# A change to a kernel

A Trainium2 kernel in raw Bass. Each change is traced through the code before it is run; then its result is given, and at the end why.

## The inputs

From the reference program:

~~~python
D_MODEL = 1024
BATCH = 1
SEQ = 256
DEPTH = 2
CHUNK = 64
Q_BLOCK = 128
MEM_LEN = 256
GMLP_BLOCK = 128
A_GROUPS = 4
A_CH = 128
A_WIDTH = A_GROUPS * A_CH
B_HEADS = 4
B_HEAD_DIM = 128
B_WIDTH = B_HEADS * B_HEAD_DIM
C_HEADS = 4
C_QK_DIM = 64
C_V_DIM = 2 * C_QK_DIM
C_WIDTH = C_HEADS * C_V_DIM
D_GROUPS = 8
D_WIDTH = 512
CONV_W = 3
EVEN_IN = 2 * A_WIDTH + 3 * B_WIDTH + B_HEADS
ODD_IN = 2 * (2 * C_HEADS * C_QK_DIM) + C_WIDTH + 3 * D_WIDTH
EVEN_MIX = A_WIDTH + B_WIDTH
ODD_MIX = C_WIDTH + D_WIDTH
M_HEADS = 4
M_HEAD_DIM = D_MODEL // M_HEADS
D_FF = 2816
N_EXPERTS = 8
TOP_K = 2
D_FF_EXPERT = 3584
REL_BUCKETS = 32
REL_MAX_DIST = 128
EPS = 1e-6
N_EVEN = (DEPTH + 1) // 2
N_ODD = DEPTH // 2
HEAD_DIM = 128
RET_HEADS = D_MODEL // (2 * HEAD_DIM)
RET_DK = HEAD_DIM
RET_DV = HEAD_DIM
HGRN_HEADS = D_MODEL // (2 * HEAD_DIM)
HGRN_DK = HEAD_DIM
HGRN_DV = HEAD_DIM
RET_WIDTH = RET_HEADS * RET_DV
HGRN_WIDTH = HGRN_HEADS * HGRN_DV
RET_QK_W = RET_HEADS * RET_DK
def setup_inputs(seed=0):
    out = dict(first_inputs(seed))
    for name, value in second_inputs(seed + 1).items():
        if name != "x":
            out[name + "_2"] = value
    return out
def setup_inputs(seed=0):
    import zlib
    import numpy as np
    out = dict(_drawn_inputs(seed))
    spreads = {}
    factors = {'norm_mem_q': 3.057,
     'norm_mem_kv': 3.335,
     'diff_lambda_q1': 5.048,
     'ret_norm_w_2': 8.0,
     'hgrn_norm_w_2': 8.0,
     'hgrn_lb_logits_2': 8.0,
     'norm1_w_2': 5.809,
     'norm2_w_2': 6.62,
     'ada_b_2': 3.301,
     'conv_b_2': 34.26,
     'final_norm_w_2': 7.366}
    for name, (base, spread) in spreads.items():
        noise = np.random.default_rng([zlib.crc32(name.encode()), seed]).standard_normal(out[name].shape)
        drawn = base * np.exp(spread * noise) if base else spread * noise
        out[name] = __import__('jax').numpy.asarray(drawn.astype(out[name].dtype))
    for name, factor in factors.items():
        out[name] = (out[name] * factor).astype(out[name].dtype)
    return out
~~~

## The kernel

This version passes the check below. Parts that the changes do not touch are left out, as marked.

~~~python
from contextlib import ExitStack
import math
import numpy as np
import concourse.bass as bass
from concourse import mybir
ACT = mybir.ActivationFunctionType
ALU = mybir.AluOpType
F32 = mybir.dt.float32
F32R = mybir.dt.float32r
I32 = mybir.dt.int32
AX = mybir.AxisListType
P = 128
D = 1024
KB = D // P
S = 256
NT = S // P
CHUNK = 64
H = 4
EPS = 1e-6
D_FF = 2816
FB = D_FF // P
NE = 8
FE = 3584
FBE = FE // P
CAP = 128
PASSES = -(-S // CAP)
# ... lines 27 to 32 stand in the diff
LN_SPLIT = 2.0 ** 63
# ... lines 34 to 54 left out
def unit_table():
# ... lines 56 to 67 left out
    def ffn(i, gate, up, dn, l):
# ... lines 69 to 87 left out
    before = len(units)
# ... lines 89 to 150 left out
        self.at = {}
        self.turn = {}
    def plan(self, key, n, banks=range(8)):
        for i in range(n):
            b = banks[self.turn.get(banks, 0) % len(banks)]
            self.turn[banks] = self.turn.get(banks, 0) + 1
            self.at[key, i] = (b, self.uses[b])
            self.uses[b] += 1
    def bank(self, key, i=0):
        return self.at[key, i][0]
    def wait_free(self, eng, key, i=0):
        b, n = self.at[key, i]
        if n:
            eng.wait_ge(self.free[b], n)
    def wait_full(self, eng, key, i=0):
        b, n = self.at[key, i]
        eng.wait_ge(self.full[b], n + 1)
    def wait_drained(self, eng, key, i=0):
        b, n = self.at[key, i]
        eng.wait_ge(self.free[b], n + 1)
    def filled(self, ins, key, i=0):
        ins.then_inc(self.full[self.at[key, i][0]], 1)
    def drained(self, ins, key, i=0):
        ins.then_inc(self.free[self.at[key, i][0]], 1)
def build(nc, w, out):
    ctx = ExitStack()
    with ctx:
# ... lines 178 to 190 left out
        xT = sb("xT", [P, KB, S])
# ... lines 192 to 195 left out
        Z, Z_r = sb_both("Z", [P, 11 * 1024])
        flog = sb("flog", [H, S])
        sg = sb("sg", [P, 2, S])
# ... lines 199 to 201 left out
        modc = sb("modc", [P, 96])
# ... lines 203 to 205 left out
        bank = [ctx.enter_context(nc.psum_tensor(f"bank{i}", [P, 512], F32)) for i in range(8)]
# ... lines 207 to 210 left out
        def col(name, i, n=1):
            o = COLS[name][0] + i
            return cols[:, o:o + n]
# ... lines 214 to 217 left out
        def zs(i, n=1):
            return Z[:, i * 1024:(i + n) * 1024]
        def fm(ap, nb=4):
            return ap.rearrange("p (b s) -> p b s", b=nb)
        tcur = [0]
        def tny(n):
            a = tiny[:, tcur[0]:tcur[0] + n]
            tcur[0] += n
            return a
# ... lines 227 to 233 left out
        gA = tny(8)
# ... lines 235 to 241 left out
        den = tny(2)
        early_root = tny(1)
# ... lines 244 to 249 stand in the diff
        w_full = [sem(f"w_full{i}") for i in range(MSLOT)]
# ... lines 251 to 267 left out
        PER = dict(sq=8, sqa=1, rc=1, hrc=1, xn=8, xh=8, xl=0, mh=8, ml=8, fa=1, fb=1, fc=1, wf=1, wfh=1, vsq=1, vss=1, vrm=1, vn=1, ya=4, ws0=1,
# ... lines 269 to 275 stand in the diff
            inst -= sum(i < inst for i in ABSENT.get(name, ()))
            eng.wait_ge(sems[name], PER[name] * inst + k)
        SPLIT = {k: i for i, k in enumerate(("f", "f.out", "m0.q", "m0.out", "ffn0", "o", "o.out", "m1.q", "m1.out", "b0",
                                             "b0.out", "ffn1", "b1", "b1.out", "ffn2"))}
        low_base, n = {}, 0
        for key in SPLIT:
# ... lines 282 to 310 left out
        quarters, first_quarter, release, wu_count = [], {}, [], 0
        for nm, j in units:
# ... lines 313 to 315 left out
            last_down = nm.endswith(".d") and j == FB // 4
            for q in range(2 if last_down else 4):
# ... lines 318 to 323 stand in the diff
                    release.append((nm, 2 * j + 1))
                elif nm.endswith(".gu") or nm.endswith(".d") or nm in TOKEN_MAJOR:
                    wu_count += 1
                    release.append(("wu", wu_count))
# ... lines 328 to 334 stand in the diff
        for k, n in (("f.q", 4), ("f.f", 1), ("f.k", 4), ("line", 1), ("f.S", 4), ("nrm1", 1), ("f.v", 2), ("f.u", 2), ("spread1", 1), ("f.u2", 2),
                     ("f.vv", 2), ("f.pT", 4), ("f.gm", 4), ("f.pv", 4), ("f.res", 8)):
# ... lines 337 to 339 left out
        def plan_mem(l, i):
            for k, n in ((f"m{l}.k", 4), (f"nrm{i}", 1), (f"m{l}.k4", 4), (f"spread{i}", 1),
                         (f"m{l}.q", 8), (f"m{l}.S", 4), (f"m{l}.v", 4),
                         (f"m{l}.pT", 4), (f"m{l}.pv", 4), (f"m{l}.res", 8)):
# ... lines 344 to 360 stand in the diff
        for k, n in (("rl", 1), ("nrm6", 1), ("hm", 4), ("rp", 1)):
            G.plan(k, n)
        for k in ("nrm8", "turn8", "spread8"):
# ... lines 364 to 370 stand in the diff
                G.plan(f"b{l}.lv{lv}", 2, LO)
            for k, n in ((f"b{l}.lvx", 1), (f"b{l}.rpv", 2), (f"b{l}.hpv", 2), (f"b{l}.res", 4)):
# ... lines 373 to 377 left out
            for n in range(2):
# ... lines 379 to 385 stand in the diff
        xnf = xn[:, :, :].rearrange("p b s -> p (b s)")
        mhf = mhat[:, :, :].rearrange("p b s -> p (b s)")
        h_raw = Z[:, FB * S:2 * FB * S].rearrange("p (f s) -> p f s", f=FB)
        h_hi = Z_r[:, 0:FB * S].rearrange("p (f s) -> p f s", f=FB)
        h_lo = Z_r[:, FB * S:2 * FB * S].rearrange("p (f s) -> p f s", f=FB)
# ... lines 391 to 396 stand in the diff
        HE_hi, HE_lo = (Z_r[:, at + i * FBE * CAP:at + (i + 1) * FBE * CAP] for i in range(2))
# ... lines 398 to 426 left out
                eng.wait_ge(sems["wu"], n)
# ... lines 428 to 438 left out
        def gcol(i):
            return {0: lambda kb: col("norm_mix", kb), 1: lambda kb: ones[:, 0:1], 2: lambda kb: col("norm_mem_q", kb),
                    3: lambda kb: col("norm_ffn", kb), 4: lambda kb: col("norm_mix", 8 + kb),
                    5: lambda kb: col("norm_mem_q", 8 + kb), 6: lambda kb: col("norm_ffn", 8 + kb),
                    8: lambda kb: gain78[:, kb:kb + 1], 12: lambda kb: col("final2", kb)}.get(
                i, lambda kb: gA[:, kb:kb + 1])
# ... lines 445 to 536 left out
        def _(pe):
# ... lines 538 to 541 left out
            def weights(nm, j, q):
                Q = first_quarter[nm, j] + q
                pe.wait_ge(sems["wlo"], Q + 1)
                return wh(Q), raw(Q, ring_r)
            def used(mm, nm, j, q):
                key, n = release[first_quarter[nm, j] + q]
                if key == "wu":
                    mm.then_inc(sems["wu"], 1)
            def block_products(dst, hi, lo, x_hi, x_lo, have_hi, have_lo, order=range(KB)):
# ... lines 551 to 555 left out
                for n, kb in enumerate(order):
# ... lines 557 to 563 stand in the diff
                    for n in range(2):
                        hi, lo = ws[n]
# ... lines 566 to 576 stand in the diff
            def split_ready(inst):
# ... lines 578 to 592 stand in the diff
                    hi, lo = weights(nm, j, m)
                    G.wait_free(pe, key, i)
                    have_hi, have_lo = have if m == 0 else (ready, ready)
                    G.filled(block_products(bank[G.bank(key, i)][:, 0:S], hi, lo, x_hi, x_lo, have_hi, have_lo, order),
                             key, i)
            def proj_in_two(nm, key, have, order, between):
                have_hi, have_lo = have
                for half in range(2):
                    for m in range(4):
# ... lines 602 to 605 left out
                        dst = bank[G.bank(key, m)][:, 0:S]
# ... lines 607 to 618 left out
            def proj_t(nm, j, x_hi=xh, x_lo=xl, between=None):
                for q in range(4):
# ... lines 621 to 623 left out
                    for k in range(2):
                        kb = 2 * q + k
                        c = slice(k * 512, (k + 1) * 512)
                        for t in range(NT):
# ... lines 628 to 630 left out
                            dst = bank[G.bank(nm, 2 * j + t)][:, :]
# ... lines 632 to 635 left out
            def keep_busy(key, n):
                for _ in range(n):
                    pe.matmul(bank[G.bank(key)][:, 0:S], ident, const[:, 0:S], start=True, stop=True)
# ... lines 639 to 646 stand in the diff
                        W(pe, "sq", i, kb + 1)
                    for t in range(NT):
                        mm = pe.matmul(bank[G.bank(key)][:, t:t + 1], sqb(i, kb)[:, t * P:(t + 1) * P], ones[:, 0:1],
                                       start=(n == 0 and t == 0), stop=(kb == KB - 1), skip_group_check=True)
                G.filled(mm, key)
# ... lines 652 to 667 stand in the diff
            def head_norm_sums(i, sq):
# ... lines 669 to 695 left out
            def pv(i, h, v):
# ... lines 697 to 699 left out
                for kt in range(2):
                    mm = pe.matmul(bank[G.bank(key, h)][:, 0:S], v(kt), pT[:, h, kt, :],
# ... lines 702 to 719 stand in the diff
                            if g == 0:
# ... lines 721 to 725 left out
                def out_products(d, f, hi, lo):
                    dst = bank[G.bank(key, d // 2)][:, (d % 2) * S:(d % 2 + 1) * S]
# ... lines 728 to 753 left out
            dst = bank[G.bank("f.f")][:, 0:S]
# ... lines 755 to 803 left out
            def mem_attention(l, ni, smi, pvi):
# ... lines 805 to 841 left out
                have = (lambda kb: W(pe, "xh", SPLIT[f"m{l}.out"], kb + 1),
                        lambda kb: G.wait_drained(pe, f"m{l}.pv", kb // 2))
                for j in range(2):
# ... lines 845 to 852 stand in the diff
                G.wait_free(pe, "o.bm", h)
# ... lines 854 to 1011 left out
            for g in range(4):
                if g % 2 == 0:
                    pe.wait_ge(M1["ylo"], 2 * NE + 1 + g // 2)
                for k in range(2):
                    d = 2 * g + k
                    dst = bank[LAST_BANK[g]][:, k * S:(k + 1) * S]
# ... lines 1018 to 1039 left out
                               quad[:, 2 + t:3 + t].to_broadcast([P, P]), ident, start=True, stop=True)
            G.filled(mm, "spread8")
# ... lines 1042 to 1051 stand in the diff
                for i in range(4):
# ... lines 1053 to 1134 left out
        def _(act):
            at = [0]
            def prep(n=1):
                for Q in range(at[0], at[0] + n):
                    nm, j, q = quarters[Q]
                    if Q < 2:
                        act.wait_ge(first_in[Q], 16)
                    elif q == 0 or Q == 2:
                        wait_unit(act, unit_no[nm, j])
                    if Q_MOE <= Q < Q_MOE + 4:
                        act.wait_ge(M1["used"], 4 * NU * NE)
                    elif Q >= 4:
                        wait_quarter_used(act, Q - 4)
                    act.activation(wh(Q), raw(Q), ACT.Copy).then_inc(sems["whi"], 1)
                at[0] += n
            def squares(i, src=xT, kbs=range(KB)):
                for kb in kbs:
                    wait_src(act, i, kb)
                    act.activation(sqb(i, kb), src[:, kb, :], ACT.Square).then_inc(sems["sq"], 1)
            def root(i):
                key = f"nrm{i}"
# ... lines 1156 to 1161 stand in the diff
                sqrt_table()
                squares(i)
                root(i)
            def split_x(i, base=None, kbs=range(KB)):
                for kb in kbs:
# ... lines 1167 to 1171 left out
                    ins.then_inc(sems["xh"], 1)
            def split_rows(src, b0, ready):
                for b in range(4):
                    ready(b)
                    act.activation(XH[:, b0 + b, :], fm(src)[:, b, :], ACT.Copy).then_inc(sems["xh"], 1)
# ... lines 1177 to 1180 left out
            def evac(key, i, dst, func=ACT.Copy, scale=1.0, width=S, off=0):
                G.wait_full(act, key, i)
                G.drained(act.activation(dst, bank[G.bank(key, i)][:, off:off + width], func, scale=scale), key, i)
# ... lines 1184 to 1224 left out
            act.activation(f2, f2, ACT.Ln, bias=1.0).then_inc(sems["fb"], 1)
# ... lines 1226 to 1249 left out
                act.activation(XH[:, 4 + h, :], bank[G.bank("f.pv", h)][:, 0:S], ACT.Copy).then_inc(sems["xh"], 1)
# ... lines 1251 to 1253 left out
            act.activation(lbc[:, 0:8], lbc[:, 0:8], ACT.Exp).then_inc(sems["lb2"], 1)
# ... lines 1255 to 1257 left out
            def mem_attention(l, ni, smi, pvi):
# ... lines 1259 to 1279 left out
                for h in range(H):
                    G.wait_full(act, f"m{l}.pv", h)
                    act.activation(XH[:, 2 * h:2 * h + 2, :].rearrange("p a b -> p (a b)"),
                                   bank[G.bank(f"m{l}.pv", h)][:, :], ACT.Copy).then_inc(sems["xh"], 2)
# ... lines 1284 to 1297 stand in the diff
                    G.wait_drained(act, f"ffn{i}.gu{fb // 2}", fb % 2)
                    act.activation(h_hi[:, fb, :], h_raw[:, fb, :], ACT.Copy).then_inc(sems["hh"], 1)
                def gated(fb):
                    W(act, "cv1", l, fb + 1)
                    if fb >= 2:
                        G.wait_drained(act, f"ffn{i}.gu{fb // 2 - 1}", fb % 2)
                    act.activation(sg[:, fb % 2, :], cv[:, fb % 2, :], ACT.Silu).then_inc(sems["cv2"], 1)
# ... lines 1305 to 1322 stand in the diff
                        if fb:
# ... lines 1324 to 1332 left out
            act.wait_ge(c_in, 16)
# ... lines 1334 to 1347 stand in the diff
                exps(2, True, [h])
# ... lines 1349 to 1383 left out
                .then_inc(sems["rt"], 1)
# ... lines 1385 to 1430 left out
            for l in range(2):
                if l == 0:
# ... lines 1433 to 1436 left out
                    G.drained(act.activation(sums8[:, :], bank[G.bank("nrm8")][0:2, 0:S], ACT.Copy), "nrm8")
# ... lines 1438 to 1450 stand in the diff
                act.activation(T10, z, ACT.Exp, scale=-1.0).then_inc(sems["z0"], 1)
                link(act, act.activation(T9, z, ACT.Abs), "ac")
                link(act, act.activation(T9, T9, ACT.Exp, scale=-1.0), "ac")
                act.activation(zs(8), z, ACT.Sigmoid, scale=-1.0).then_inc(sems["kk"], 1)
# ... lines 1455 to 1498 left out
        def _(dve):
            def dlink(ins):
                link(dve, ins, "dc")
            at = [0]
            waiting = [(l, j, m) for nm, j in units if nm.startswith("ada") for l in [int(nm[3])] for m in range(4)]
            def modulation():
                l, j, m = waiting.pop(0)
# ... lines 1506 to 1511 left out
                ins = dve.scalar_tensor_tensor(out=prod, in0=prod, scalar=1.0, in1=c_act[:, :], op0=ALU.mult, op1=ALU.mult,
                                               accum_out=modc[:, o:o + 1])
# ... lines 1514 to 1519 stand in the diff
            def low(n=1, rows=True):
                for Q in range(at[0], at[0] + n):
                    nm, j, q = quarters[Q]
                    dve.wait_ge(sems["whi"], Q + 1)
                    dve.tensor_tensor(raw(Q, ring_r), raw(Q), wh(Q).bitcast(F32), ALU.subtract).then_inc(sems["wlo"], 1)
                    if rows and waiting and unit_no[f"ada{waiting[0][0]}", waiting[0][1]] < unit_no[nm, j]:
                        modulation()
                at[0] += n
            def add_squares(i, kbs):
                for kb in kbs:
                    W(dve, "sq", i, kb + 1)
                    ins = dve.tensor_tensor(sqb(i, 0), sqb(i, 0), sqb(i, kb), ALU.add)
# ... lines 1532 to 1534 left out
                        dlink(ins)
# ... lines 1536 to 1549 stand in the diff
            def norm(i, src=xT, dst=xn):
                norm_column(i)
                norm_apply(i, src, dst)
            def x_low(inst, base=None):
                for kb in range(KB):
                    W(dve, "xh", SPLIT[inst], kb + 1)
                    hi = XH[:, kb, :].bitcast(F32)
                    if base is None:
                        ins = dve.tensor_tensor(xn_r[:, kb, :], xn[:, kb, :], hi, ALU.subtract)
# ... lines 1559 to 1562 left out
                    ins.then_inc(sems["xl"], 1)
# ... lines 1564 to 1567 left out
                        .then_inc(sems["xl"], 1)
# ... lines 1569 to 1574 left out
            def evac(key, i, dst, width=S):
                G.wait_full(dve, key, i)
                G.drained(dve.tensor_copy(dst, bank[G.bank(key, i)][:, 0:width]), key, i)
# ... lines 1578 to 1685 left out
            dve.tensor_tensor(lbc[:, 4:8], l1, lbc[:, 8:12], ALU.subtract).then_inc(sems["lb1"], 1)
# ... lines 1687 to 1709 left out
            def mem_attention(l, ni, smi, pvi):
# ... lines 1711 to 1728 left out
                for h in range(H):
                    W(dve, "xh", SPLIT[f"m{l}.out"], 2 * h + 2)
                    G.drained(dve.tensor_tensor(xn_r[:, 2 * h:2 * h + 2, :].rearrange("p a b -> p (a b)"),
                                                bank[G.bank(f"m{l}.pv", h)][:, :],
                                                XH[:, 2 * h:2 * h + 2, :].rearrange("p a b -> p (a b)").bitcast(F32),
# ... lines 1734 to 1739 stand in the diff
                        add_squares(3 + 3 * l, [m - 1] if m == 5 else [5, 6])
                    if m < 4 or (l == 0 and m < 7):
                        low(rows=m < 4)
                    if l == 1:
# ... lines 1744 to 1753 stand in the diff
                    key, f = f"ffn{i}.gu{fb // 2}", fb % 2
                    if i == 0:
# ... lines 1756 to 1763 stand in the diff
                        .then_inc(sems["hl"], 1)
                for fb in range(FB):
                    f = fb % 2
                    low()
                    if i == 0:
                        hidden(fb)
                        low()
# ... lines 1771 to 1777 stand in the diff
                        in1=cv[:, f, 1:S], op0=ALU.mult, op1=ALU.add))
                    dve.scalar_tensor_tensor(
                        out=cv[:, f, 2:S], in0=a[:, 0:S - 2], scalar=col("conv_w2", 3 * l * FB + fb),
                        in1=cv[:, f, 2:S], op0=ALU.mult, op1=ALU.add).then_inc(sems["cv1"], 1)
# ... lines 1782 to 1786 left out
                if i:
                    hidden(FB - 1)
                    hidden_low(FB - 2)
# ... lines 1790 to 1795 stand in the diff
                    b = bank[G.bank(key, g)]
                    if gate is None:
                        ins = dve.tensor_tensor(xT[:, 2 * g:2 * g + 2, :], b[:, :].rearrange("p (a s) -> p a s", a=2),
                                                xT[:, 2 * g:2 * g + 2, :], ALU.add)
                    else:
                        for k in range(2):
                            m = 2 * g + k
                            ins = dve.scalar_tensor_tensor(out=xT[:, m, :], in0=b[:, k * S:(k + 1) * S],
                                                           scalar=modc[:, gate + m:gate + m + 1], in1=xT[:, m, :],
                                                           op0=ALU.mult, op1=ALU.add)
# ... lines 1806 to 1814 stand in the diff
            low(4)
# ... lines 1816 to 1819 left out
            for h in range(H):
                G.wait_full(dve, "o.bm", h)
                b = bank[G.bank("o.bm", h)]
                dve.tensor_tensor(BM[:, h, 0, 0:P], b[:, P:S], cst("chunk_mask")[:, P:2 * P], ALU.add)
                G.drained(dve.tensor_tensor(BM[:, h, 1, :], b[:, 0:S], cst("chunk_mask"), ALU.add), "o.bm", h)
            for h in range(H):
                G.wait_drained(dve, "o.bm", h)
# ... lines 1827 to 1896 left out
            dlink(dve.tensor_tensor(gA, gA, col("norm1", 0, 8), ALU.mult))
# ... lines 1898 to 1921 left out
            dve.memset(tiny[:, 255:256], 0.0).then_inc(sems["r2"], 1)
            sel2, comb2 = selr.rearrange("p t e -> p (t e)"), comb.rearrange("p t e -> p (t e)")
            dve.tensor_scalar(sel2, sel2, 2.0, None, ALU.is_lt).then_inc(sems["r1"], 1)
# ... lines 1925 to 2028 left out
            dve.tensor_scalar(m8, m8, 1.0 / D, EPS, ALU.mult, ALU.add).then_inc(sems["mp"], 1)
# ... lines 2030 to 2032 left out
            def final_rows(kbs):
                for kb in kbs:
                    ins = dve.scalar_tensor_tensor(out=xT[:, kb, :], in0=xT[:, kb, :], scalar=col("norm_final", kb),
                                                   in1=bank[G.bank("spread8")][:, S:2 * S], op0=ALU.mult, op1=ALU.mult)
                    if kb == KB - 1:
                        G.drained(ins, "spread8")
            dve.wait_ge(swap_in, 16)
            dve.wait_ge(lmask_in, 16)
            for l in range(2):
                o = 48 * l
                if l == 0:
                    norm_apply(8, hold=True)
                    x_low("b0", 0)
                    for n in range(4):
                        low(1)
# ... lines 2048 to 2056 stand in the diff
                cosb = swp(LATE, "cos")
                sinb = swp(LATE, "sin")
# ... lines 2059 to 2071 left out
                dve.memset(tiny[:, 255:256], 0.0).then_inc(sems["kq"], 1)
# ... lines 2073 to 2198 left out
                dlink(dve.tensor_scalar(gA, modc[:, o + 32:o + 40], 1.0, None, ALU.add))
# ... lines 2200 to 2214 stand in the diff
    def put(name, rows):
# ... lines 2216 to 2252 left out
def expert_stream(inputs):
    gate, up, dn = (np.asarray(inputs["moe_w_" + n])[0] for n in ("gate", "up", "down"))
    gu = np.stack([a.reshape(NE, KB, P, FE // 256, 256) for a in (gate, up)], 4)
    gu = gu.transpose(0, 3, 2, 1, 4, 5).reshape(NE, FE // 256, P, 4096)
# ... lines 2257 to 2284 left out
~~~

## The check

Each version is built for the chip and then run in the instruction-level simulator with its race detector on. The run must end, and the outputs must be finite and agree with the reference within bounds. A version can fail by a data race, a semaphore race, a deadlock, NaN or inf, wrong values, a read of memory that it has not written, or a refusal by the build. The simulator fills memory that was never written with NaN and refuses most reads of bytes that still belong to an earlier tile.

## Change 1, to the kernel above

~~~diff
--- before.py
+++ after.py
@@ -27,6 +27,9 @@
 NSLOT = 6
 MSLOT = NSLOT + 1
 NADA = 12
+UW = S + 4
+PLAIN = {3: 0, 4: 1, 9: 2, 10: 3, 11: 4}
+SHIFT = {9: 24, 10: 48, 11: 72}
 LAM_INIT = 0.8 - 0.6 * math.exp(-0.3)
 NEG = -1e30
 SPAN = S + P
@@ -244,6 +247,7 @@
         both = tny(16).rearrange("p (kb i) -> p kb i", i=2)
         gain78 = tny(8)
         quad, root78 = tny(4), tny(2)
+        shifts = tny(4)
         psum_full = [sem(f"psum_full{i}") for i in range(8)]
         psum_free = [sem(f"psum_free{i}") for i in range(8)]
         G = Groups(psum_full, psum_free)
@@ -269,7 +273,7 @@
                    smax=4, sexp=4, p=4, pc=4, hsq=4, y=4, rgs=1, lam1=1, lam2=1, act0=1,
                    sg=FB, cv0=FB, cv1=FB, cv2=FB, adar=NADA, hh=FB, hl=FB, sgz=1,
                    yd=4, z0=1, z1=1, z2=1, kk=1, rot=2, dd=8, ee=8, xx=8,
-                   wu=0, whi=0, wlo=0, mp=1, mq=1, lb1=1, lb2=1, r1=1, r2=1, rt=1, kq=1, dc=0, ac=0)
+                   uh=8, ul=8, fr=1, wu=0, whi=0, wlo=0, mp=1, mq=1, lb1=1, lb2=1, r1=1, r2=1, rt=1, kq=1, dc=0, ac=0)
         sems = {k: sem("s_" + k) for k in PER}
         ABSENT = {"sq": (7,), "sqa": (7, 8), "rc": (7,), "xn": (7,)}
         def W(eng, name, inst, k=1):
@@ -318,6 +322,8 @@
                 quarters.append((nm, j, q))
                 if last_down:
                     release.append((f"{nm[:4]}.res", 3))
+                elif nm in ("ffn1.gu", "ffn2.gu") and j == 0 and q == 0:
+                    release.append((f"{nm[:4]}.g0", 0))
                 elif nm.endswith(".gu") and q % 2:
                     release.append((f"{nm}{j}", q // 2))
                 elif nm in TOKEN_MAJOR and q == 3:
@@ -328,7 +334,6 @@
                 else:
                     release.append((psum_key(nm), 4 * j + q))
         Q_MOE = first_quarter[units[U_MOE]]
-        EXPOSED = (3, 4, 9, 10, 11)
         LO, HI = range(0, 4), range(4, 8)
         G.plan("nrm0", 1)
         G.plan("spread0", 1)
@@ -344,17 +349,26 @@
                 G.plan(k, n)
             for n in range(4):
                 G.at[f"m{l}.k", 4 + n] = G.at[f"m{l}.k4", n]
-        def plan_ffn(i, ni):
-            G.plan(f"nrm{ni}", 1)
-            G.plan(f"spread{ni}", 1)
-            for j in range(FB // 2):
+        def plan_ffn(i, ni, res):
+            if i:
+                G.plan(f"ffn{i}.g0", 1, (G.bank(res, 0),))
+            first = G.bank(res, 1 if i else 0)
+            G.plan(f"ffn{i}.gu0", 1, (first,))
+            G.plan(f"nrm{ni}", 1, (G.bank(res, 4),))
+            G.plan(f"spread{ni}", 1, (G.bank(res, 5),))
+            G.turn[LO] = first + 1
+            G.plan(f"ffn{i}.gu0b", 1, LO)
+            G.at[f"ffn{i}.gu0", 1] = G.at[f"ffn{i}.gu0b", 0]
+            for j in range(1, FB // 2):
                 G.plan(f"ffn{i}.gu{j}", 2, LO)
             G.plan(f"ffn{i}.res", 4, HI)
         plan_mem(0, 2)
-        plan_ffn(0, 3)
-        G.plan("nrm4", 1)
-        G.plan("spread4", 1)
-        for k, n in (("o.q", 4), ("o.k", 4), ("o.bm", 4), ("o.SA", 4), ("o.v", 2), ("o.SB", 4), ("o.h", 4),
+        plan_ffn(0, 3, "m0.res")
+        G.plan("o.q", 4, LO)
+        G.plan("nrm4", 1, (4,))
+        G.plan("spread4", 1, (5,))
+        G.turn[range(8)] = 0
+        for k, n in (("o.k", 4), ("o.bm", 4), ("o.SA", 4), ("o.v", 2), ("o.SB", 4), ("o.h", 4),
                      ("o.gb", 4), ("o.gc", 4), ("o.pT", 4), ("o.pv", 4), ("hn0", 1), ("hb0", 2), ("o.res", 8)):
             G.plan(k, n)
         plan_mem(1, 5)
@@ -364,7 +378,16 @@
             G.plan(k, 1)
         LAST_BANK = (4, 5, 6, 7)
         for l in range(2):
-            for k, n in ((("nrm10", 1), ("spread10", 1)) if l else ()) + ((f"b{l}.hf", 4), (f"b{l}.hq", 4), (f"b{l}.rq", 4), (f"b{l}.rk", 4),
+            if l:
+                G.plan("b1.hf", 4, LO)
+                G.plan("nrm10", 1, (4,))
+                G.plan("spread10", 1, (5,))
+                G.plan("b1.hq", 4, (6, 7, 4, 0))
+                G.turn[range(8)] = 1
+            else:
+                G.plan("b0.hf", 4)
+                G.plan("b0.hq", 4)
+            for k, n in ((f"b{l}.rq", 4), (f"b{l}.rk", 4),
                          (f"b{l}.rot", 4), (f"b{l}.hi", 2), (f"b{l}.rS", 4)):
                 G.plan(k, n)
             for lv in range(8):
@@ -379,7 +402,7 @@
                 G.at[f"b{l}.hg", 2 + n] = G.at[f"b{l}.hg{2 + n}", 0]
             for n in range(4):
                 G.at[f"b{l}.res", 4 + n] = G.at[f"b{l}.res4", n]
-            plan_ffn(l + 1, 9 + 2 * l)
+            plan_ffn(l + 1, 9 + 2 * l, f"b{l}.res")
         G.plan("nrm12", 1)
         G.plan("spread12", 1)
         xnb = lambda kb: xn[:, kb, :]
@@ -391,6 +414,9 @@
         mn_hi = Z_r[:, 0:2048].rearrange("p (kb s) -> p kb s", kb=KB)
         mn_lo = swap_r[:, :].rearrange("p (kb s) -> p kb s", kb=KB)
         wf_hi, wf_lo = Z_r[:, 0:1024], Z_r[:, 1024:2048]
+        plain_hi, plain_lo = (Z_r[:, i * KB * UW:(i + 1) * KB * UW].rearrange("p (kb s) -> p kb s", kb=KB) for i in range(2))
+        roots = Z[:, 17 * S:18 * S]
+        first_rows = Z[:, 18 * S:20 * S].rearrange("p (g s) -> p g s", g=2)
         hm = zs(0, 2).rearrange("p (t d) -> p t d", t=2)
         xg = fm(zs(4, 2), KB)
         at = 2048
@@ -557,7 +583,7 @@
                     have_lo(kb)
                     mm = pe.matmul(dst, hi[:, kb * P:(kb + 1) * P], x_lo(kb), start=False, stop=(n == KB - 1))
                 return mm
-            def two_blocks(dsts, ws, x_hi, x_lo, have_hi, have_lo, one_bank=False):
+            def two_blocks(dsts, ws, x_hi, x_lo, have_hi, have_lo, one_bank=False, within=None):
                 for kb in range(KB):
                     a = slice(kb * P, (kb + 1) * P)
                     have_hi(kb)
@@ -566,11 +592,23 @@
                         pe.matmul(dsts[n], hi[:, a], x_hi(kb), start=(kb == 0 and not (one_bank and n)), stop=False,
                                   skip_group_check=one_bank)
                         pe.matmul(dsts[n], lo[:, a], x_hi(kb), start=False, stop=False, skip_group_check=one_bank)
+                    if within:
+                        within(kb)
                 for kb in range(KB):
                     have_lo(kb)
                     done = [pe.matmul(dsts[n], ws[n][0][:, kb * P:(kb + 1) * P], x_lo(kb), start=False, stop=(kb == KB - 1),
                                       skip_group_check=one_bank) for n in range(2)]
                 return done
+            def plain_blocks(i, dsts, ws, one_bank=False):
+                n, width = PLAIN[i], S + 2 if i in SHIFT else S
+                def norm_between(kb):
+                    if kb == 4:
+                        norm_sums(i)
+                    elif kb == KB - 1:
+                        norm_spread(i)
+                return two_blocks([d[:, 0:width] if width > S else d for d in dsts], ws,
+                                  lambda kb: plain_hi[:, kb, 0:width], lambda kb: plain_lo[:, kb, 0:width],
+                                  lambda kb: W(pe, "uh", n, kb + 1), lambda kb: W(pe, "ul", n, kb + 1), one_bank, norm_between)
             ready = lambda kb: None
             xh = lambda kb: XH[:, kb, :]
             xl = lambda kb: xn_r[:, kb, :]
@@ -578,15 +616,19 @@
                 n, order = SPLIT[inst], (4, 5, 6, 7, 0, 1, 2, 3) if inst == "o.out" else range(KB)
                 return (lambda kb: W(pe, "xh", n, order.index(kb) + 1),
                         lambda kb: W(pe, "xl", 0, low_base[inst] + order.index(kb) + 1))
-            def proj_f(nm, j, key, x_hi=xh, x_lo=xl, have=(ready, ready), order=range(KB), between=None, paired=False):
-                if paired:
-                    ws = [weights(nm, j, m) for m in range(2)]
+            def proj_f(nm, j, key, x_hi=xh, x_lo=xl, have=(ready, ready), order=range(KB), between=None, paired=False, plain=None):
+                for p in range(0, 4 if plain else 2 if paired else 0, 2):
+                    ws = [weights(nm, j, p + m) for m in range(2)]
                     for m in range(2):
-                        G.wait_free(pe, key, 4 * j + m)
-                    done = two_blocks([bank[G.bank(key, 4 * j + m)][:, 0:S] for m in range(2)], ws, x_hi, x_lo, *have)
+                        G.wait_free(pe, key, 4 * j + p + m)
+                    dsts = [bank[G.bank(key, 4 * j + p + m)] for m in range(2)]
+                    if plain and p == 0:
+                        done = plain_blocks(plain, [d[:, 0:S + 2] if plain in SHIFT else d[:, 0:S] for d in dsts], ws)
+                    else:
+                        done = two_blocks([d[:, 0:S] for d in dsts], ws, x_hi, x_lo, *have)
                     for m in range(2):
-                        G.filled(done[m], key, 4 * j + m)
-                for m in range(2 if paired else 0, 4):
+                        G.filled(done[m], key, 4 * j + p + m)
+                for m in range(4 if plain else 2 if paired else 0, 4):
                     if between:
                         between(m)
                     i = 4 * j + m
@@ -639,8 +681,6 @@
             def norm_sums(i):
                 key, first = f"nrm{i}", KB - direct(i)
                 G.wait_free(pe, key)
-                if i in EXPOSED:
-                    keep_busy(key, 2)
                 W(pe, "sqa", i)
                 for n, kb in enumerate([0] + list(range(first, KB))):
                     if n:
@@ -652,16 +692,11 @@
             def norm_spread(i):
                 key = f"spread{i}"
                 G.wait_free(pe, key)
-                if i in EXPOSED:
-                    keep_busy(key, 1)
                 W(pe, "rc", i)
                 for t in range(NT):
                     mm = pe.matmul(bank[G.bank(key)][:, t * P:(t + 1) * P], rcol[:, i % 2, t:t + 1].to_broadcast([P, P]),
                                    ident, start=True, stop=True)
                 G.filled(mm, key)
-                if i in EXPOSED:
-                    G.wait_drained(pe, f"nrm{i}")
-                    keep_busy(f"nrm{i}", 2)
             def norm(i):
                 norm_sums(i)
                 norm_spread(i)
@@ -702,18 +737,25 @@
                                    start=(kt == 0), stop=(kt == 1))
                 G.filled(mm, key, h)
             def ffn(i, ni, inst):
-                norm(ni)
                 have_hi, have_lo = split_ready(inst)
                 for j in range(FB // 2):
                     key = f"ffn{i}.gu{j}"
                     for f in range(2):
-                        if j == 0 and f == 0:
-                            ws = [weights(f"ffn{i}.gu", 0, g) for g in range(2)]
-                            G.wait_free(pe, key, 0)
-                            done = two_blocks([bank[G.bank(key, 0)][:, g * S:(g + 1) * S] for g in range(2)], ws, xh, xl,
-                                              have_hi, have_lo, one_bank=True)
-                            used(done[0], f"ffn{i}.gu", 0, 0)
-                            G.filled(done[1], key, 0)
+                        if j == 0:
+                            ws = [weights(f"ffn{i}.gu", 0, 2 * f + g) for g in range(2)]
+                            G.wait_free(pe, key, f)
+                            dst = bank[G.bank(key, f)]
+                            if f == 0 and i:
+                                G.wait_free(pe, f"ffn{i}.g0")
+                                done = plain_blocks(ni, [bank[G.bank(f"ffn{i}.g0")][:, 0:S + 2], dst[:, 0:S + 2]], ws)
+                                G.filled(done[0], f"ffn{i}.g0")
+                            elif f == 0:
+                                done = plain_blocks(ni, [dst[:, g * S:(g + 1) * S] for g in range(2)], ws, one_bank=True)
+                            else:
+                                done = two_blocks([dst[:, g * S:(g + 1) * S] for g in range(2)], ws, xh, xl,
+                                                  have_hi, have_lo, one_bank=True)
+                            used(done[0], f"ffn{i}.gu", 0, 2 * f)
+                            G.filled(done[1], key, f)
                             continue
                         for g in range(2):
                             hi, lo = weights(f"ffn{i}.gu", j, 2 * f + g)
@@ -845,8 +887,7 @@
                     proj_f(f"m{l}.out", j, f"m{l}.res", have=have if j == 0 else (ready, ready))
             mem_attention(0, 2, 1, 1)
             ffn(0, 3, "ffn0")
-            norm(4)
-            proj_f("o.q", 0, "o.q", have=split_ready("o"), paired=True)
+            proj_f("o.q", 0, "o.q", have=split_ready("o"), plain=4)
             proj_f("o.k", 0, "o.k")
             pe.wait_ge(tile_in, 16)
             for h in range(H):
@@ -1042,10 +1083,8 @@
             keep_busy("nrm8", 2)
             pe.wait_ge(swap_in, 16)
             for l in range(2):
-                if l:
-                    norm(10)
                 rq, rk, rv, hq, kk, hi = fm(zs(0)), fm(zs(1)), zs(2), fm(zs(4)), fm(zs(8)), zs(6)
-                proj_f(f"b{l}.hf", 0, f"b{l}.hf", have=split_ready(f"b{l}"), paired=True)
+                proj_f(f"b{l}.hf", 0, f"b{l}.hf", have=split_ready(f"b{l}"), paired=True, plain=10 if l else None)
                 proj_f(f"b{l}.hq", 0, f"b{l}.hq")
                 proj_f(f"b{l}.rq", 0, f"b{l}.rq")
                 proj_f(f"b{l}.rk", 0, f"b{l}.rk")
@@ -1156,6 +1195,15 @@
                 G.wait_full(act, key)
                 G.drained(act.activation(rcol[:, i % 2, :], bank[G.bank(key)][:, 0:NT], ACT.Sqrt, scale=1.0 / D, bias=eps),
                           key)
+            def plain_high(i, kb):
+                if kb == 0 and i in SHIFT:
+                    act.activation(plain_hi[:, :, S:S + 2], modc[:, SHIFT[i]:SHIFT[i] + KB].unsqueeze(2).to_broadcast([P, KB, 2]),
+                                   ACT.Copy)
+                act.activation(plain_hi[:, kb, 0:S], xT[:, kb, :], ACT.Copy, scale=gcol(i)(kb)).then_inc(sems["uh"], 1)
+            def root_rows(i):
+                key = f"spread{i}"
+                G.wait_full(act, key)
+                G.drained(act.activation(roots, bank[G.bank(key)][:, 0:S], ACT.Copy), key)
             def sqrt_table():
                 link(act, act.activation(early_root, eps, ACT.Sqrt), "ac")
             def norm(i):
@@ -1284,14 +1332,15 @@
                 prep(4)
             def ffn(i, ni, base=None):
                 sqrt_table()
-                squares(ni, kbs=range(0, 4))
-                for kb in range(4, 7):
-                    prep()
+                for kb in range(KB):
+                    if 4 <= kb < 7:
+                        prep()
                     squares(ni, kbs=[kb])
-                squares(ni, kbs=[7])
+                    plain_high(ni, kb)
+                prep()
                 root(ni)
+                root_rows(ni)
                 split_x(ni, base)
-                prep()
                 l = i - 1
                 cv = mhf[:, 0:512].rearrange("p (b s) -> p b s", b=2)
                 def hidden_high(fb):
@@ -1305,18 +1354,23 @@
                 for fb in range(FB):
                     key, f = f"ffn{i}.gu{fb // 2}", fb % 2
                     prep()
-                    G.wait_full(act, key, f)
+                    if fb:
+                        G.wait_full(act, key, f)
+                        gate = bank[G.bank(key, f)][:, 0:S]
+                    else:
+                        W(act, "fr", i)
+                        gate = first_rows[:, 0, :]
                     if i == 0:
                         if fb >= 2:
                             G.wait_drained(act, f"ffn{i}.gu{fb // 2 - 1}", f)
-                        act.activation(sg[:, f, :], bank[G.bank(key, f)][:, 0:S], ACT.Silu).then_inc(sems["sg"], 1)
+                        act.activation(sg[:, f, :], gate, ACT.Silu).then_inc(sems["sg"], 1)
                         prep()
                         if fb:
                             hidden_high(fb - 1)
                     else:
                         if fb >= 2:
                             W(act, "cv2", l, fb - 1)
-                        act.activation(cv[:, f, :], bank[G.bank(key, f)][:, 0:S], ACT.Identity,
+                        act.activation(cv[:, f, :], gate, ACT.Identity,
                                        scale=col("conv_w2", (3 * l + 2) * FB + fb),
                                        bias=col("conv_b2", l * FB + fb)).then_inc(sems["cv0"], 1)
                         prep()
@@ -1334,14 +1388,18 @@
             act.activation(c_act[:, :], c_act[:, :], ACT.Silu).then_inc(sems["act0"], 1)
             mem_attention(0, 2, 1, 1)
             ffn(0, 3)
-            squares(4)
+            for kb in range(KB):
+                squares(4, kbs=[kb])
+                plain_high(4, kb)
             act.wait_ge(line_out, 16)
             act.dma_start(tileR, bass.AP(line_dram, 0, [[1, P], [SPAN, H], [1, S]])).then_inc(tile_in, 16)
             root(4)
+            root_rows(4)
             split_x(4)
             prep(2)
             for h in range(4):
-                evac("o.q", h, fm(zs(0))[:, h, :], scale=float(CHUNK) ** -0.5)
+                if h >= 2:
+                    evac("o.q", h, fm(zs(0))[:, h, :], scale=float(CHUNK) ** -0.5)
                 prep()
             prep(4)
             for h in range(H):
@@ -1438,13 +1496,17 @@
                     W(act, "mp", 0)
                     act.activation(quad, quad, ACT.Sqrt).then_inc(sems["mq"], 1)
                 else:
-                    squares(10)
+                    for kb in range(KB):
+                        squares(10, kbs=[kb])
+                        plain_high(10, kb)
                     root(10)
+                    root_rows(10)
                 split_x(8 + 2 * l, 48 * l)
                 prep(2)
                 z, E, T9, T10 = zs(5), zs(3), zs(9), zs(10)
                 for m in range(4):
-                    evac(f"b{l}.hf", m, z[:, m * S:(m + 1) * S])
+                    if l == 0 or m >= 2:
+                        evac(f"b{l}.hf", m, z[:, m * S:(m + 1) * S])
                     prep()
                 for m in range(4):
                     G.wait_drained(act, f"b{l}.hf", m)
@@ -1514,6 +1576,7 @@
                 if m == 3:
                     ins.then_inc(sems["adar"], 1)
             def modulation_done(l):
+                assert not [w for w in waiting if w[0] == l]
                 W(dve, "adar", l, NADA)
                 mods = modc[:, 48 * l:48 * l + 48]
                 dlink(dve.tensor_tensor(mods, mods, col("ada_b", 48 * l, 48), ALU.add))
@@ -1536,14 +1599,34 @@
             def norm_column(i):
                 G.wait_drained(dve, f"nrm{i}")
                 dve.reciprocal(rcol[:, i % 2, :], rcol[:, i % 2, :]).then_inc(sems["rc"], 1)
+            def plain_low(i, kb):
+                W(dve, "uh", PLAIN[i], kb + 1)
+                if kb == 0 and i in SHIFT:
+                    dve.tensor_tensor(plain_lo[:, :, S:S + 2],
+                                      modc[:, SHIFT[i]:SHIFT[i] + KB].unsqueeze(2).to_broadcast([P, KB, 2]),
+                                      plain_hi[:, :, S:S + 2].bitcast(F32), ALU.subtract)
+                dve.scalar_tensor_tensor(out=plain_lo[:, kb, 0:S], in0=xT[:, kb, :], scalar=gcol(i)(kb),
+                                         in1=plain_hi[:, kb, 0:S].bitcast(F32), op0=ALU.mult, op1=ALU.subtract)\
+                    .then_inc(sems["ul"], 1)
+            def scaled(dst, i, key, n, off=0, scale=1.0):
+                G.wait_drained(dve, f"spread{i}")
+                return dve.scalar_tensor_tensor(out=dst, in0=bank[G.bank(key, n)][:, off:off + S], scalar=scale,
+                                                in1=roots, op0=ALU.mult, op1=ALU.mult)
             def norm_apply(i, src=xT, dst=xn, hold=False):
                 key = f"spread{i}"
-                G.wait_full(dve, key)
+                if i in PLAIN:
+                    G.wait_drained(dve, key)
+                    root_row = roots
+                else:
+                    G.wait_full(dve, key)
+                    root_row = bank[G.bank(key)][:, 0:S]
                 g = gcol(i)
                 for kb in range(KB):
                     dve.scalar_tensor_tensor(out=dst[:, kb, :], in0=src[:, kb, :], scalar=g(kb),
-                                             in1=bank[G.bank(key)][:, 0:S], op0=ALU.mult, op1=ALU.mult)\
+                                             in1=root_row, op0=ALU.mult, op1=ALU.mult)\
                         .then_inc(sems["xn"], 1)
+                if i in PLAIN:
+                    return
                 W(dve, "xn", i, KB)
                 if not hold:
                     G.drained(dve.memset(tiny[:, 255:256], 0.0), key)
@@ -1734,6 +1817,8 @@
                                                 ALU.subtract), f"m{l}.pv", h)
                 for m in range(8):
                     residual(f"m{l}.res", blocks=[m])
+                    if l == 0 and m:
+                        plain_low(3, m - 1)
                     if m == 4:
                         add_squares(3 + 3 * l, range(1, 4))
                     elif m in (5, 6):
@@ -1744,10 +1829,28 @@
                         W(dve, "xn", 5, KB)
                         G.wait_drained(dve, f"m{l}.res", m)
                         dve.tensor_scalar(xg[:, m, :], xT[:, m, :], gcol(6)(m), None, ALU.mult).then_inc(sems["xn"], 1)
+                if l == 0:
+                    plain_low(3, KB - 1)
             def ffn(i, ni, inst, base=None, gate=None):
-                norm(ni)
+                low(rows=False)
+                norm_column(ni)
+                norm_apply(ni)
+                first = bank[G.bank(f"ffn{i}.gu0", 0)]
+                if i:
+                    gates = bank[G.bank(f"ffn{i}.g0")]
+                    G.wait_full(dve, f"ffn{i}.g0")
+                    dve.tensor_copy(shifts[:, 0:1], gates[:, S:S + 1])
+                    G.drained(scaled(first_rows[:, 0, :], ni, f"ffn{i}.g0", 0), f"ffn{i}.g0")
+                    G.wait_drained(dve, f"ffn{i}.g0")
+                    dve.tensor_scalar(first_rows[:, 0, :], first_rows[:, 0, :], shifts[:, 0:1], None, ALU.add)\
+                        .then_inc(sems["fr"], 1)
+                    G.wait_full(dve, f"ffn{i}.gu0", 0)
+                    dve.tensor_copy(shifts[:, 1:2], first[:, S:S + 1])
+                else:
+                    G.wait_full(dve, "ffn0.gu0", 0)
+                    scaled(first_rows[:, 0, :], ni, "ffn0.gu0", 0).then_inc(sems["fr"], 1)
+                scaled(first_rows[:, 1, :], ni, f"ffn{i}.gu0", 0, 0 if i else S)
                 x_low(inst, base)
-                low(rows=False)
                 l = i - 1
                 cv = mhf[:, 0:512].rearrange("p (b s) -> p b s", b=2)
                 def hidden(fb):
@@ -1756,8 +1859,13 @@
                         W(dve, "sg", 0, fb + 1)
                     else:
                         W(dve, "cv2", l, fb + 1)
-                    G.drained(dve.tensor_tensor(h_raw[:, fb, :], bank[G.bank(key, f)][:, S:2 * S], sg[:, f, :],
-                                                ALU.mult), key, f)
+                    if fb == 0 and i:
+                        ins = dve.scalar_tensor_tensor(out=h_raw[:, fb, :], in0=first_rows[:, 1, :], scalar=shifts[:, 1:2],
+                                                       in1=sg[:, f, :], op0=ALU.add, op1=ALU.mult)
+                    else:
+                        up = bank[G.bank(key, f)][:, S:2 * S] if fb else first_rows[:, 1, :]
+                        ins = dve.tensor_tensor(h_raw[:, fb, :], up, sg[:, f, :], ALU.mult)
+                    G.drained(ins, key, f)
                 def hidden_low(fb):
                     W(dve, "hh", i, fb + 1)
                     dve.tensor_tensor(h_lo[:, fb, :], h_raw[:, fb, :], h_hi[:, fb, :].bitcast(F32), ALU.subtract)\
@@ -1771,7 +1879,7 @@
                         if fb:
                             hidden_low(fb - 1)
                         continue
-                    a = bank[G.bank(f"ffn{i}.gu{fb // 2}", f)]
+                    a = bank[G.bank(f"ffn{i}.gu{fb // 2}", f)] if fb else first_rows[:, 0, :]
                     W(dve, "cv0", l, fb + 1)
                     dlink(dve.scalar_tensor_tensor(
                         out=cv[:, f, 1:S], in0=a[:, 0:S - 1], scalar=col("conv_w2", (3 * l + 1) * FB + fb),
@@ -1790,6 +1898,10 @@
                 hidden_low(FB - 1)
                 low(16)
                 low(4 if i < 2 else 2, rows=False)
+                if i == 1:
+                    modulation_done(1)
+                    dlink(dve.tensor_scalar(gA, modc[:, 56:64], 1.0, None, ALU.add))
+                    dlink(dve.tensor_tensor(gA, gA, col("norm1", 8, 8), ALU.mult))
                 for g in range(4):
                     key = f"ffn{i}.res"
                     G.wait_full(dve, key, g)
@@ -1806,9 +1918,20 @@
                     G.drained(ins, key, g)
                     if g:
                         add_squares(4 if i == 0 else 8 + 2 * i, ((), (1,), (2, 3), (4, 5))[g])
+                        if i < 2:
+                            for kb in (2 * g - 2, 2 * g - 1):
+                                plain_low(4 + 6 * i, kb)
+                if i < 2:
+                    for kb in (6, 7):
+                        plain_low(4 + 6 * i, kb)
             mem_attention(0, 2, 1, 1)
             ffn(0, 3, "ffn0")
-            norm(4)
+            norm_column(4)
+            norm_apply(4)
+            for h in range(2):
+                G.wait_full(dve, "o.q", h)
+            for h in range(2):
+                G.drained(scaled(fm(zs(0))[:, h, :], 4, "o.q", h, scale=float(CHUNK) ** -0.5), "o.q", h)
             x_low("o")
             low(2, rows=False)
             dve.memset(BM[:, :, 0, P:S], NEG)
@@ -2048,9 +2171,15 @@
                         final_rows(range(2 * n, 2 * n + 2))
                     low(2)
                 else:
-                    dlink(dve.tensor_scalar(gA, modc[:, o + 8:o + 16], 1.0, None, ALU.add))
-                    dlink(dve.tensor_tensor(gA, gA, col("norm1", 8 * l, 8), ALU.mult))
-                    norm(10)
+                    norm_column(10)
+                    norm_apply(10)
+                    zf = fm(zs(5))
+                    for m in range(2):
+                        G.wait_full(dve, "b1.hf", m)
+                        dve.tensor_copy(shifts[:, 2 + m:3 + m], bank[G.bank("b1.hf", m)][:, S:S + 1])
+                        dlink(scaled(zf[:, m, :], 10, "b1.hf", m))
+                    for m in range(2):
+                        G.drained(dve.tensor_scalar(zf[:, m, :], zf[:, m, :], shifts[:, 2 + m:3 + m], None, ALU.add), "b1.hf", m)
                     x_low("b1", o)
                     low(6)
                 z, E, T9, T10, kk, hq = zs(5), zs(3), zs(9), zs(10), zs(8), zs(4)
@@ -2200,15 +2329,16 @@
                 dlink(dve.tensor_tensor(gA, gA, col("norm2", 8 * l, 8), ALU.mult))
                 for m in range(8):
                     residual(f"b{l}.res", o + 16, [m])
+                    if m:
+                        plain_low(9 + 2 * l, m - 1)
                     if m == 4:
                         add_squares(9 + 2 * l, range(1, 4))
                     elif m in (5, 6):
                         add_squares(9 + 2 * l, [m - 1] if m == 5 else [5, 6])
                     if m < 7:
                         low()
+                plain_low(9 + 2 * l, KB - 1)
                 ffn(l + 1, 9 + 2 * l, f"ffn{l + 1}", o + 24, o + 40)
-                if l == 0:
-                    modulation_done(1)
             norm(12)
 def columns(inputs):
     table = np.zeros((P, NCOLS), np.float32)
~~~

### Trace

1. The hunks in order.
   - Constants `UW`=260, `PLAIN`, `SHIFT`; `shifts = tny(4)`.
   - Semaphores `uh`, `ul` (8 per instance) and `fr` (1).
   - `release` gains `ffn1.g0`/`ffn2.g0` for quarter 0 of gu unit 0.
   - `EXPOSED` and its `keep_busy` calls go.
   - `plan_ffn` takes banks from the residual. `o.q`, `nrm4`, `spread4`, `b1.hf`, `nrm10`, `spread10` and `b1.hq` get new banks.
   - New views of `Z`: `plain_hi`, `plain_lo`, `roots`, `first_rows`.
   - PE: `two_blocks(within)`, `plain_blocks`, `proj_f(plain)`, and `ffn` with both halves of j=0 paired.
   - ACT: `plain_high`, `root_rows`, `fr` waits; it skips the first two evacuations of `o.q` and `b1.hf`.
   - DVE: `plain_low`, `scaled`, `norm_apply` from `roots`, first rows in `ffn`, and `modulation_done(1)` moved into `ffn(1)`.

2. `Z` ranges, in fp32 columns: `plain_hi` 0..2080, `plain_lo` 2080..4160, `roots` 4352..4608, `first_rows` 4608..5120. `h_hi` is 0..5632 and `h_lo` 5632..11264. Can `plain_high(4)` overwrite rows that the down product still reads? A `res` bank fills only in the last down quarters (j=5, two quarters: f=20 and 21). Those rows lie at 5120..5632 and above 10752, outside all four views. Can `hidden_high(0)` overwrite `plain_hi` too early? It follows `sg` or `cv2`, hence `fr`, which follows a full bank from the last plain matmul. Both close.

3. Semaphore values. `PLAIN` maps 3,4,9,10,11 to 0..4, the order of use, so `uh` and `ul` go 8,16,24,32,40. In `ffn(0)`, `W(act,"fr",0)` asks for 1, and the later ones ask for 2 and 3. DVE increments once per `ffn` on either arm. The values agree.

4. Can PE stall ACT inside `plain_blocks`? At kb=4 PE enters `norm_sums` and waits for squares up to kb=7, with gu quarters 0 and 1 unreleased. ACT does `prep()` at kb=4,5,6 and once after the loop. DVE does low for m<7 plus one in `ffn`, then 44 in the loop, 16 and 4. With 44 gu and 22 down quarters that puts gu quarters 0..3 at m=4,5,6 and the one in `ffn`, and leaves two for the next unit. Quarter Q waits for Q-4, so those four wait only on the output projection. ACT reaches square 7, PE sums, ACT roots, `norm_column` increments `rc`, PE spreads, and `root_rows` drains. No cycle.

5. Could `plain_low` stall DVE? At m=5 it waits for `uh` 5, which ACT gives after the prep at kb=4 and residual 4. DVE did residual 4 one trip earlier. The last, kb=7, follows residual 7. It closes.

6. Banks. Under `plan_ffn`, use order is g0, gu0, nrm, spread, gu0b, which is plan order. `nrm` uses the bank of residual 4, which PE reaches after `uh` 5, so that residual has been read. For 4 and 10, banks 4 and 5 are fixed; `wait_free` guards them. Releases: `used(done[0], ..., 0, 0)` finds `ffn1.g0` for i=1 and increments no `wu`; `G.filled(done[0], "ffn1.g0")` is the release. For i=0 it increments `wu`. The counts match. Some residual bank numbers rest on left-out plan lines.

7. Shift columns. `modc[24:32]`, `[48:56]` and `[72:80]` are the bases given to `ffn` and `split_x`. Is the layer-1 modulation ready for `plain_high(10, 0)`? DVE now runs `modulation_done(1)` and both linked `gA` lines before the `ffn1.res` loop, and ACT's `squares(10)` waits for that loop's xT. No low stands between the old and new places, so the pending rows are the same. A width of 258 fits a 512-column bank. Column S carries the shift product unscaled and is added after the row scaling, which is the wanted arithmetic.

8. `o.q` and `b1.hf`. DVE writes `zs(0)` columns 0..512, over `plain_hi` kb=0,1, after waiting full on both blocks. The second is filled by PE's last plain matmul, and matmuls complete in program order by the Trainium skill's TensorE page. For b1, the scaled rows are linked before the shift is added, and ACT waits for all four `hf` drains before using z. `roots` lies in `zs(4)`, the later hq; hq products need `xl`, which DVE produces after its last read of `roots`. These close.

9. Same-engine DVE dependencies in `ffn`. For i≥1, row 0 has `G.wait_drained(dve, f"ffn{i}.g0")` before its reread. `shifts[:,1:2]` and row 1 are read in `hidden(0)` after `cv2`; ACT gives it after `cv1`, and DVE gives `cv1` after both writes. Ordered.

10. Does i=0 have the same cover for row 1? The lines are `scaled(first_rows[:, 0, :], ...).then_inc(sems["fr"], 1)`, then `scaled(first_rows[:, 1, :], ni, f"ffn{i}.gu0", 0, ...)` with no increment, then `x_low`. `hidden(0)` then takes `up = first_rows[:, 1, :]` after `W(dve, "sg", 0, 1)`. ACT's Silu for sg 1 waits on `fr` 1, which belongs to row 0 and comes before the row 1 write. `sg` therefore says nothing of row 1.

11. Other DVE waits between that write and the read. `x_low` waits on `xh`, which comes from `split_x` after `xn`, older than row 1. `low()` waits on `whi` for gu1 quarter 0; ACT's prep there waits for gu0 quarter 0, released by `wu` at the plain matmul, which is also older. No wait covers the `xl` or `wlo` increments that follow row 1. Only `modulation()`, if it runs in that low and its left-out lines wait on DVE's own work, could cover it; its printed lines show no such wait.

12. Does issue order suffice? The Trainium skill's VectorE page says the drain between two Vector instructions does not make a same-engine read-after-write safe, though one intervening op hides it in measurement. Eight `x_low` ops and a low intervene, so values may well be right. A detector that goes by ordering still sees a write and a read that no semaphore orders. The kernel treats every like pair so, with `dlink` in `add_squares` and `G.wait_drained(dve, "o.bm", h)`.

13. Weighing: deadlock, aliasing and counts close on the printed lines. Free space in `tiny` cannot be formed. The one open place is row 1 of `first_rows` in `ffn(0)`, written and read on DVE with no increment on the write and no wait between that covers it, on every schedule unless hidden modulation lines wait. The forecast is a data race there.

Verdict before the run: it fails with a data race (chance of passing: 36 in 100).

### Result

The version failed with a data race.

~~~text
RaceCondition: Single-core race (core 0)
READ(Z) without proper synchronization with prior op WRITE(Z) which is DVE instruction #280, but this READ is only synchronized with DVE instructions through #279.
Prior Instruction I-19546 : DVE TensorScalarPtr wait:S[psum_free5]>=12 out=[dt.float32@Z_set+4864:[[11264, 128], [1, 256]]] in=[dt.float32@bank0_set+256:[[512, 128], [1, 256]], 1, dt.float32@Z_set+4352:[[11264, 128], [1, 256]]] op0=AluOpType.mult reverse0=False op1=AluOpType.mult reverse1=False apply_transpose=False is_tensor_scalar_addr=False is_scalar_tensor_tensor=True is_tensor_tensor_scan=False negate_second_output=False 
Current Instruction I-19569 : DVE TensorTensor wait:S[s_sg]>=1 out=[dt.float32@Z_set+5632:[[11264, 128], [1, 256]]] in=[dt.float32@Z_set+4864:[[11264, 128], [1, 256]], dt.float32@sg_set:[[512, 128], [1, 256]]] op=AluOpType.mult  update:S[psum_free0]++1
~~~

## Trying a fix

Steps 10 and 11 found this. DVE #280 writes `Z` column 4864, row 1 of `first_rows`; the read waits only for `s_sg` >= 1, which reaches #279 through `fr`. A repair must make `fr` cover both rows; incrementing on the second write does so without another wait.

~~~diff
--- before.py
+++ after.py
@@ -1849,6 +1849,8 @@
                 else:
                     G.wait_full(dve, "ffn0.gu0", 0)
-                    scaled(first_rows[:, 0, :], ni, "ffn0.gu0", 0).then_inc(sems["fr"], 1)
-                scaled(first_rows[:, 1, :], ni, f"ffn{i}.gu0", 0, 0 if i else S)
+                    scaled(first_rows[:, 0, :], ni, "ffn0.gu0", 0)
+                last_row = scaled(first_rows[:, 1, :], ni, f"ffn{i}.gu0", 0, 0 if i else S)
+                if not i:
+                    last_row.then_inc(sems["fr"], 1)
                 x_low(inst, base)
                 l = i - 1
~~~

In `ffn(0)` the Silu now waits for the second row's write, so `sg` 1 carries both rows back to DVE. `fr` still rises once per `ffn`, and both writes need only waits already met, so neither a count nor a cycle changes. In the later layers `cv1` and `cv2` cover row 1. What remains is a fault that this early race hid, in the new `Z` views or on left-out lines. Chance of passing: 77 in 100.

The patched version passed the check.

The run confirms the order in the simulator; the patched version was not run on a chip. The patch cures the fault, and `fr` still rises once per `ffn`. It gives up the overlap of the first Silu in `ffn(0)` with the row 1 write, though that Silu reads row 0 alone. "A repair must make `fr` cover both rows" is too strong: a DVE wait on an increment of the row 1 write would also do.

## Why change 1 failed

The rule, a semaphore for a read after a write on DVE, is from the message and the Trainium skill's VectorE page. That page also measures that one intervening DVE op removes the stale read; here eight `x_low` ops and at least one in `low()` stand between. Before the change `hidden(0)` read its up product from the PSUM bank that PE had filled, so no row written by DVE stood between.

The trace in hindsight. The forecast was right, and step 10 decided it. One detail is false, in step 2: for i of 1 or 2, `fr` follows the full of `ffn{i}.g0`, which `done[0]` fills, the last plain matmul but one. The answer there still holds, since `hidden_high(0)` waits for the drain of `gu0`, which DVE gives in `hidden(0)`, after its `G.wait_full(dve, f"ffn{i}.gu0", 0)` on the bank that `done[1]` fills. The recount agrees: `fr` 1, 2, 3 over the three calls, first rows at 4608 and 4864, gu quarters 0 to 3 taken before the loop's first `low()`. Step 11 left the unseen `modulation()` lines open; the result settles that nothing there covers the write. Step 6 rested on left-out plan lines and step 13 left `tiny` space unformed; the patched version, which keeps both, settles them for the simulator. Step 12's doubt about values on a chip stays open: not run.

To carry over. When the Vector engine rereads what it wrote itself, as here once a result has moved from a PSUM bank into an SBUF row, check that before the reread there stands an explicit drain, or some wait of that engine that descends from an increment on that write or on a later one of its engine instructions (not a nop or `sem_inc`). A handshake through another engine that was started by the preceding write does not cover it.
